# A change to a kernel

A Trainium2 kernel in Tile for eight cores. Each change is traced through the code before it is run; then its result is given, and at the end why.

## The inputs

From the reference program:

~~~python
D_MODEL = 1024
BATCH = 1
SEQ = 1024
DEPTH = 2
GRID_W = 64
CTX_LEN = 256
HEAD_DIM = 64
N_Q_HEADS = 16
N_KV_HEADS = 4
Q_PER_KV = N_Q_HEADS // N_KV_HEADS
D_ATTN = N_Q_HEADS * HEAD_DIM
D_KV = N_KV_HEADS * HEAD_DIM
D_LRU = D_MODEL
LRU_BLOCKS = 16
LRU_BLOCK = D_LRU // LRU_BLOCKS
CONV_W = 4
CONV_PAD_LEFT = 2
LRU_C = 8.0
ROPE_THETA = 10000.0
Q_BLOCK = 128
EPS = 1e-6
D_IN = 2 * D_ATTN + 2 * D_KV + 2 * D_LRU + 2 * D_MODEL
kernel_name = "hybrid_gqa_rglru_dit_trunk"
_drawn_inputs = setup_float32
def setup_float32(seed: int = 0) -> dict:
    key = jax.random.key(0)
    ks = jax.random.split(key, 20)
    def nrm(k, shape, s):
        return jax.random.normal(k, shape, jnp.float32) * s
    a0 = jax.random.uniform(ks[14], (DEPTH, 2, D_LRU), jnp.float32, minval=0.9, maxval=0.999)
    return {
        "x": nrm(ks[0], (BATCH, SEQ, D_MODEL), 1.0),
        "c": nrm(ks[1], (BATCH, D_MODEL), 1.0),
        "ctx": nrm(ks[2], (BATCH, CTX_LEN, D_MODEL), 1.0),
        "c_ctx": nrm(ks[3], (D_MODEL,), 1.0),
        "norm_g": 1.0 + nrm(ks[4], (DEPTH, D_MODEL), 0.05),
        "w_mod": nrm(ks[5], (DEPTH, D_MODEL, 3 * D_MODEL), 0.5 * D_MODEL ** -0.5),
        "b_mod": nrm(ks[6], (DEPTH, 3 * D_MODEL), 0.01),
        "w_in": nrm(ks[7], (DEPTH, D_MODEL, D_IN), D_MODEL ** -0.5),
        "q_norm_g": 1.0 + nrm(ks[8], (DEPTH, HEAD_DIM), 0.05),
        "k_norm_g": 1.0 + nrm(ks[9], (DEPTH, HEAD_DIM), 0.05),
        "conv_w": nrm(ks[10], (DEPTH, CONV_W, D_LRU), CONV_W ** -0.5),
        "conv_b": nrm(ks[11], (DEPTH, D_LRU), 0.01),
        "lru_gate_w": nrm(ks[12], (DEPTH, 2, 2, LRU_BLOCKS, LRU_BLOCK, LRU_BLOCK), LRU_BLOCK ** -0.5),
        "lru_gate_b": nrm(ks[13], (DEPTH, 2, 2, D_LRU), 0.01),
        "lru_lambda": jnp.log(a0) - jnp.log1p(-a0),
        "w_a_out": nrm(ks[15], (DEPTH, D_ATTN, D_MODEL), D_ATTN ** -0.5),
        "w_b_out": nrm(ks[16], (DEPTH, D_LRU, D_MODEL), D_LRU ** -0.5),
        "w_out": nrm(ks[17], (DEPTH, D_MODEL, D_MODEL), D_MODEL ** -0.5),
    }
def setup_float32(seed=0):
    import zlib
    import numpy as np
    out = dict(_drawn_inputs(seed))
    spreads = {}
    factors = {'ctx': 6.576,
     'c_ctx': 3.161,
     'norm_g': 3.872,
     'b_mod': 5.01,
     'q_norm_g': 8.0,
     'k_norm_g': 8.0,
     'conv_b': 8.0,
     'lru_gate_b': 8.0}
    for name, (base, spread) in spreads.items():
        noise = np.random.default_rng([zlib.crc32(name.encode()), seed]).standard_normal(out[name].shape)
        drawn = base * np.exp(spread * noise) if base else spread * noise
        out[name] = __import__('jax').numpy.asarray(drawn.astype(out[name].dtype))
    for name, factor in factors.items():
        out[name] = (out[name] * factor).astype(out[name].dtype)
    return out
def setup_inputs():
    return {k: jnp.asarray(v).astype(jnp.bfloat16) for k, v in setup_float32(0).items()}
~~~

## The kernel

This version passes the check below. Parts that the changes do not touch are left out, as marked.

~~~python
import numpy as np
import concourse.bass as bass
from concourse import mybir
AF = mybir.ActivationFunctionType
OP = mybir.AluOpType
AX = mybir.AxisListType
F32 = mybir.dt.float32
F16 = mybir.dt.float16
BF = mybir.dt.bfloat16
I32 = mybir.dt.int32
G8 = [list(range(8))]
EPS = 1e-6
def input_shard_spec():
    ax = ("core_a", "core_b", "hbm")
    return {"x": (None, ax, None), "ctx": (None, ax, None)}
def _rope_tables():
    freqs = 10000.0 ** (-np.arange(16, dtype=np.float64) / 16)
# ... lines 18 to 24 stand in the diff
        tab[:, t, 1] = np.sin(ang)
    return tab.reshape(128, 512)
def kernel(tc, ins, outs):
    nc = tc.nc
    pid = nc.sync.partition_id()
    kvh = pid // 2
    V, S, P, T = nc.vector, nc.scalar, nc.gpsimd, nc.tensor
# ... lines 32 to 37 left out
    id32_d = nc.inline_tensor(np.eye(128, dtype=np.float32), name="id32c")
# ... lines 39 to 41 left out
    with ExitStack() as st:
        sb = st.enter_context(tc.sbuf_pool(name="sb", bufs=1))
        sb3 = st.enter_context(tc.sbuf_pool(name="sb3", bufs=3))
        sb2 = st.enter_context(tc.sbuf_pool(name="sb2", bufs=2))
        ps_1 = st.enter_context(tc.psum_pool(name="ps_1", bufs=3))
# ... lines 47 to 59 left out
        def weave(*streams):
            for _ in wv(*streams):
                pass
        def pj():
            return ps_p.tile([128, 512], F32, name="pj", tag="pj")
        def s1t():
            return ps_1.tile([128, 512], F32, name="s1", tag="s1")
        def s2t():
            return ps_2.tile([128, 2, 256], F32, name="s2")
        csl = bass.ds(pid * 128, 128)
        prc = sb.tile([16, 128], BF, name="prc")
        pra = sb.tile([22, 128], BF, name="pra")
        prb = sb.tile([22, 128], BF, name="prb")
# ... lines 73 to 81 stand in the diff
        def load_wmod(l):
            wm = ins["w_mod"][l].rearrange("(k p) c -> p k c", p=128)
            return [nc.sync.dma_start(out=wmod[l][:, :, t, :], in_=wm[:, :, bass.ds(pid * 128 + t * 1024, 128)]) for t in range(3)]
        warm = sb.tile([128, 1], F32, name="warm")
# ... lines 86 to 94 stand in the diff
        nc.sync.dma_start(out=pra[0:16, :], in_=ins["norm_g"].rearrange("l (k p) -> (l k) p", p=128))
        def load_cols(l, dep1=None, dep2=None):
            wi = ins["w_in"][l].rearrange("(k p) c -> p k c", p=128)
            wt = sb.tile([128, 8, 384], BF, name="wt")
            wu = sb.tile([128, 8, 256], BF, name="wu")
            def ld(dst, src, dep=None):
# ... lines 101 to 118 stand in the diff
            for src, dep in zip((wi[:, :, 4608:5632], wi[:, :, 5632:6656],
                        ins["w_b_out"][l].rearrange("(k p) c -> p k c", p=128),
                        ins["w_a_out"][l].rearrange("(k p) c -> p k c", p=128),
                        ins["w_out"][l].rearrange("(k p) c -> p k c", p=128)), deps):
                w = sb3.tile([128, 8, 1024], BF, name="big")
# ... lines 124 to 126 left out
        cols = load_cols(0, dep1=True)
# ... lines 128 to 134 left out
        def newton(y, x, shape, tag):
            c = 0.703952253
            t = sb.tile(shape, F32, name=tag)
            V.tensor_scalar(out=t[:].bitcast(I32), in0=x.bitcast(I32), scalar1=1, scalar2=None, op0=OP.arith_shift_right)
            V.tensor_scalar(out=y.bitcast(I32), in0=t[:].bitcast(I32), scalar1=-1.0, scalar2=1595932665.0, op0=OP.mult, op1=OP.add)
            for m, a in ((-1.0, 2.38924456), (-0.5 * c * c * c, 1.5 * c)):
                V.tensor_tensor(out=t[:], in0=y, in1=y, op=OP.mult)
                V.scalar_tensor_tensor(out=t[:], in0=t[:], scalar=m, in1=x, op0=OP.mult, op1=OP.mult)
# ... lines 143 to 151 stand in the diff
        Gm, Sh, Gt = [], [], []
        def rsqrt_norm(xsq):
            p = s1t()
# ... lines 155 to 161 stand in the diff
        def mod_mm(l):
            mp = pj()
            for t in range(3):
                for k in range(8):
                    T.matmul(mp[:, t * 4:t * 4 + 4], lhsT=wmod[l][:, k, t, :], rhs=s4[:, k, :, :], start=k == 0, stop=k == 7)
            ms = sb.tile([128, 3, 2], F32, name=f"ms{l}")
            V.tensor_reduce(out=ms[:], in_=mp[:, 0:12].rearrange("p (t c h) -> p t c h", t=3, c=2), op=OP.add, axis=AX.X)
            V.tensor_tensor(out=ms[:], in0=ms[:], in1=pa[:, 32 + 3 * l:35 + 3 * l].unsqueeze(2).to_broadcast([128, 3, 2]), op=OP.add)
            return ms
        def mod_gather(l, ms):
            with tc.collective(replica_groups=G8, shared_outs=[modall[l][:]], sems=1) as cc:
                inc = cc.remote_dma_broadcast_einops(modall[l][:], ms[:], remote_sem=cc.sems[0], repeat="R p t c -> S p R t c")
                trig = cc.last_trigger
                cc.wait_inc(cc.sems[0], inc, acquire=[modall[l][:]])
            return trig
        def mod_use(l):
            g = sb.tile([128, 8, 2], F32, name=f"gm{l}")
            V.scalar_tensor_tensor(out=g[:], in0=modall[l][:, :, 1, :], scalar=1.0, in1=pa[:, 16 + 8 * l:24 + 8 * l].unsqueeze(2).to_broadcast([128, 8, 2]), op0=OP.add, op1=OP.mult)
            Gm.append(g)
            Sh.append(modall[l][:, :, 0, :])
        def mod_gate(l):
            gt = sb.tile([128, 8, 2], F32, name=f"gt{l}")
            V.tensor_scalar(out=gt[:], in0=modall[l][:, :, 2, :], scalar1=0.25, scalar2=None, op0=OP.mult)
# ... lines 185 to 192 stand in the diff
                cc.wait_inc(cc.sems[0], inc, acquire=[hall[:]])
            return hall, trig
        ET = mybir.EngineType
        order = {ET.PE, ET.DVE, ET.Activation}
        with tc.manual_schedule(engines=order):
            V.memset(ones[:], 1.0)
# ... lines 199 to 216 stand in the diff
            ct = sb.tile([128, 16], F32, name="ct")
            S.activation(ct[:], pa[:, 0:16], AF.Tanh, scale=0.5)
            cs = sb.tile([128, 16], F32, name="cs")
            V.scalar_tensor_tensor(out=cs[:], in0=ct[:], scalar=1.0, in1=pa[:, 0:16], op0=OP.add, op1=OP.mult)
# ... lines 221 to 225 left out
            pa_ps = ps_t.tile([128, 1024], BF, name="tp", tag="s1")
            T.transpose(pa_ps[:, 0:22], pra[:, :], idb[0:22, 0:22])
            V.tensor_copy(pa[:, 16:38], pa_ps[:, 0:22])
            ms0 = mod_mm(0)
            xn = sb.tile([128, 8, 160], F32, name="xn", tag="m1")
            times_rb(xn, xT)
# ... lines 232 to 252 stand in the diff
            after(nc.sync.dma_start(out=lg[b * 64:b * 64 + 64, :, b * 64:b * 64 + 64], in_=ins["lru_gate_w"].rearrange("l d g h i j -> h i (l d g) j")[bass.ds(pid * 2 + b, 1)][0]), trig)
        for i in load_wmod(1):
            after(i, trig)
        big = load_big(0, [trig] * 5)
        after(V.tensor_copy(gqk[:], gqkb[:]), h_last)
        V.tensor_scalar(out=gqk[:, 1, :, :], in0=gqk[:, 1, :, :], scalar1=0.125, scalar2=None, op0=OP.mult)
        def tables(l, eng, eng2):
            A = sb.tile([128, 9, 2, 64], F32, name="tabA")
            B = sb.tile([128, 8, 2, 64], F32, name="tabB")
            ng = sb.tile([128, 2, 64], F32, name="ng")
            eng.tensor_scalar(out=ng[:], in0=gqk[:, :, l, :], scalar1=-1.0, scalar2=0.0, op0=OP.mult, op1=OP.add)
# ... lines 264 to 276 left out
        tab = tables(0, V, P)
        upad = sb.tile([128, 1286], F16, name="upad")
# ... lines 279 to 285 left out
        pb_ps = ps_t.tile([128, 1024], BF, name="tp", tag="s1")
# ... lines 287 to 300 left out
        V.tensor_scalar(out=spb[:], in0=lam, scalar1=-1.0, scalar2=0.0, op0=OP.mult, op1=OP.max)
        V.tensor_tensor(out=spa[:], in0=spa[:], in1=spb[:], op=OP.add)
        V.tensor_scalar(out=spc[:, 0, :], in0=spa[:], scalar1=-4.0, scalar2=None, op0=OP.mult)
        V.tensor_scalar(out=spc[:, 1, :], in0=spa[:], scalar1=2.0, scalar2=None, op0=OP.mult)
        hgb = sb.tile([128, 8], F32, name="hgb")
        V.tensor_scalar(out=hgb[:], in0=pb[:, 10:18], scalar1=0.5, scalar2=None, op0=OP.mult)
        for l in range(2):
            last = l == 1
# ... lines 309 to 322 stand in the diff
            rk = sb.tile([128, 10], F32, name="rk")
            kdT = sb.tile([128, 1280], F16, name="kdT")
            kaT = sb.tile([128, 1280], F16, name="kaT")
            qT = sb.tile([128, 1280], F16, name="qT")
            def tpt():
                return ps_t.tile([128, 1024], F16, name="tp", tag="s1")
            def kvproj(tl):
                nt, i = len(tl), tl[0]
                p = s1t()
                pv = p[:].rearrange("p (t c) -> p t c", c=128)
# ... lines 333 to 356 left out
            def ktrans(tl):
                nt, i = len(tl), tl[0]
                tp = tpt()
                for t in range(nt):
                    T.transpose(tp[:, t * 128:(t + 1) * 128], kat[:, i + t, :], id16[:])
                for t in range(nt):
                    T.transpose(tp[64:128, 512 + t * 128:512 + (t + 1) * 128], kat[:, i + t, 0:64], id16[:])
                S.copy(kaT[:, i * 128:(i + nt) * 128], tp[:, 0:nt * 128])
                S.copy(kdT[64:128, i * 128:(i + nt) * 128], tp[64:128, 512:512 + nt * 128])
            ssq = sb.tile([128, 10, 2], F32, name="ssq")
            qr = sb.tile([128, 10, 2, 64], F32, name="qr", tag="m1")
# ... lines 368 to 377 stand in the diff
                    yield
                qs = pv[:, :, 0:128]
                sq = sb2.tile([128, 4, 64], F32, name="sqk")
                S.activation(sq[:].rearrange("p (t h) d -> p t (h d)", t=2), qs, AF.Square)
# ... lines 382 to 386 left out
                else:
                    t2 = sb2.tile([128, 4, 64], F32, name="t2")
                    for t in range(2):
                        ti = i - 2 + t
# ... lines 391 to 393 left out
                        b6 = tabB[:, ti, 1, :].rearrange("p (x s f) -> p x s f", x=2, s=2)
                        for s in range(2):
# ... lines 396 to 402 stand in the diff
                m = b - a
                rv = sb.tile([128, 4, 2], F32, name="rvq")
                V.tensor_scalar(out=rv[:, 0:m, :], in0=ssq[:, a:b, :], scalar1=1.0 / 64, scalar2=EPS, op0=OP.mult, op1=OP.add)
# ... lines 406 to 408 left out
                yield
                tp = tpt()
                for t in range(m):
                    T.transpose(tp[:, t * 128:(t + 1) * 128], qtok[:, a + t, :, :].rearrange("p h d -> p (h d)"), id16[:])
# ... lines 413 to 420 stand in the diff
            def pass1(tiles, keych):
                for i in tiles:
                    for cn, (k0, kn) in enumerate(keych):
                        pr = (s1t(), s1t())
# ... lines 425 to 432 left out
            def prep2(tiles):
# ... lines 434 to 444 left out
                tp = tpt()
# ... lines 446 to 450 left out
            def fin2(tiles):
                nt = len(tiles)
                W = nt * 128
                tp = tpt()
# ... lines 455 to 463 stand in the diff
                step = 512 // W
                for hd in range(2):
                    ov = None
# ... lines 467 to 484 left out
                    if ov is None:
                        ov = pj()[:, 0:260].rearrange("p (t d) -> p t d", d=65)
# ... lines 487 to 493 left out
            g0, g1, g2 = [2, 3, 4, 5], [6, 7, 8, 9], [0, 1]
            CH = [(0, 256), (256, 512), (768, 512)]
# ... lines 496 to 511 stand in the diff
                p = pj()
                for k in range(8):
# ... lines 514 to 521 stand in the diff
                    p = pj()
                    for j in range(4):
                        o_ = UOFF[cn] - 2 + j
                        T.matmul(p[:, 0:N], lhsT=dconv[:, l * 4 + j, :], rhs=upad[:, o_:o_ + N], start=j == 0, stop=j == 3)
                    S.activation(uc[:, t0:t0 + N], p[:, 0:N], AF.Identity, bias=pb[:, 8 + l:9 + l])
                    yield
            L = {}
            def gates(d):
                if d == 0:
                    L["tr"] = sb.tile([128, 2, 1280], F32, name="tr")
                    L["ti"] = sb.tile([128, 2, 1280], F16, name="ti", tag="ti")
# ... lines 533 to 544 left out
                P.tensor_scalar(out=ti_[:, d, :], in0=ti_[:, d, :], scalar1=1.0, scalar2=1.0, op0=OP.mult, op1=OP.add)
                P.tensor_tensor(out=ti_[:, d, :], in0=ti_[:, d, :], in1=uc[:], op=OP.mult)
                yield
# ... lines 548 to 555 stand in the diff
                    V.tensor_tensor(out=w_[:, d, :], in0=w_[:, d, :], in1=ti_[:, d, :], op=OP.mult)
                    if d == 0:
                        V.tensor_tensor_scan(tr[:, 0, :], a_[:, 0, :], w_[:, 0, :], 0.0, op0=OP.mult, op1=OP.add)
                        yield
                V.tensor_tensor_scan(tr[:, 1, 0:256][:, ::-1], a_[:, 1, 0:256][:, ::-1], w_[:, 1, 0:256][:, ::-1], 0.0, op0=OP.mult, op1=OP.add)
                V.tensor_tensor_scan(tr[:, 1, 256:1280][:, ::-1], a_[:, 1, 256:1280][:, ::-1], w_[:, 1, 256:1280][:, ::-1], tr[:, 1, 0:1], op0=OP.mult, op1=OP.add)
# ... lines 562 to 569 stand in the diff
                    inc = cc.remote_dma_broadcast_einops(dst[:], src[:], remote_sem=cc.sems[0], rearrange="R p S f -> S p R f")
                    trig = cc.last_trigger
                    cc.wait_inc(cc.sems[0], inc, acquire=[dst[:]])
                return trig
            def seq(*gens):
                for g in gens:
                    yield from g
            gmt = sb.tile([128, 16, 160], F16, name="gmt", tag="gmt")
            def gmerge():
# ... lines 579 to 694 stand in the diff
~~~

## The check

Each version is built for the chip and then run in the instruction-level simulator with its race detector on. The run must end, and the outputs must be finite and agree with the reference within bounds. A version can fail by a data race, a semaphore race, a deadlock, NaN or inf, wrong values, a read of memory that it has not written, or a refusal by the build. The simulator fills memory that was never written with NaN and refuses most reads of bytes that still belong to an earlier tile. Tile gives a tile its slot at its first write; tiles of one tag take their slots in the order in which the code first writes them, while other ready work may be reordered; a deadlock over slots is found when the kernel is built.

## Change 1, to the kernel above

~~~diff
--- before.py
+++ after.py
@@ -18,7 +18,7 @@
     p = np.arange(128)
     tab = np.zeros((128, 8, 2, 32), np.float32)
     for t in range(8):
-        rows = 2 * t + p // 64
+        rows = 2 * (2 * (t % 4) + p // 64) + t // 4
         cols = p % 64
         ang = np.concatenate([rows[:, None] * freqs, cols[:, None] * freqs], 1)
         tab[:, t, 0] = np.cos(ang)
@@ -73,9 +73,9 @@
         id32 = sb.tile([128, 128], F32, name="id32")
         id16 = sb.tile([128, 128], F16, name="id16")
         idb = sb.tile([128, 128], BF, name="idb")
-        xin = sb.tile([128, 1024], BF, name="xin", tag="zaA")
+        xin = sb.tile([128, 1024], BF, name="xin", tag="zsB")
         cin = sb.tile([32, 1024], BF, name="cin", tag="zaB")
-        wmod = [sb.tile([128, 8, 3, 128], BF, name=f"wmod{l}", tag="tr" if l == 0 else "a") for l in range(2)]
+        wmod = [sb.tile([128, 8, 3, 128], BF, name=f"wmod{l}", tag="tr" if l == 0 else "ti") for l in range(2)]
         rope = sb.tile([128, 8, 2, 32], F32, name="rope")
         gqk = sb.tile([128, 2, 2, 64], F32, name="gqk")
         gqkb = sb.tile([128, 2, 2, 64], BF, name="gqkb")
@@ -86,9 +86,9 @@
         V.memset(warm[:], 0.0)
         S.activation(warm[:], warm[:], AF.Tanh)
         nc.scalar.dma_start(out=xin[:], in_=ins["x"][0])
+        nc.scalar.dma_start(out=cin[:], in_=ins["ctx"][0])
+        nc.scalar.dma_start(out=id32[:], in_=id32_d[:, :])
         load_wmod(0)
-        nc.scalar.dma_start(out=id32[:], in_=id32_d[:, :])
-        nc.scalar.dma_start(out=cin[:], in_=ins["ctx"][0])
         nc.scalar.dma_start(out=prc[0:8, :], in_=ins["c"][0].rearrange("(k p) -> k p", p=128))
         nc.scalar.dma_start(out=prc[8:16, :], in_=ins["c_ctx"].rearrange("(k p) -> k p", p=128))
         nc.sync.dma_start(out=pra[16:22, :], in_=ins["b_mod"].rearrange("l (t c) -> (l t) c", t=3)[:, csl])
@@ -101,18 +101,18 @@
                 i = nc.sync.dma_start(out=dst, in_=src)
                 if dep is not None:
                     after(i, dep)
-            ld(wt[:, :, 64:128], wi[:, :, bass.ds(kvh * 64 + 1024, 64)])
-            ld(wt[:, :, 0:64], wi[:, :, bass.ds(kvh * 64 + 1280, 64)])
+            ld(wt[:, :, 64:128], wi[:, :, bass.ds(kvh * 64 + 1024, 64)], dep2)
+            ld(wt[:, :, 0:64], wi[:, :, bass.ds(kvh * 64 + 1280, 64)], dep2)
             def rest():
-                ld(wt[:, :, 128:256], wi[:, :, bass.ds(pid * 128, 128)], dep1)
-                ld(wt[:, :, 256:384], wi[:, :, bass.ds(pid * 128 + 1536, 128)], dep1)
+                ld(wt[:, :, 128:256], wi[:, :, bass.ds(pid * 128, 128)], dep2)
+                ld(wt[:, :, 256:384], wi[:, :, bass.ds(pid * 128 + 1536, 128)], dep2)
             def rest2(dep2):
                 ld(wu[:, :, 0:128], wi[:, :, bass.ds(pid * 128 + 2560, 128)], dep2)
                 ld(wu[:, :, 128:256], wi[:, :, bass.ds(pid * 128 + 3584, 128)], dep2)
             if dep1 is None:
                 rest()
-                rest2(None)
-            return wt, wu, rest, rest2
+            rest2(dep2)
+            return wt, wu
         def load_big(l, deps):
             wi = ins["w_in"][l].rearrange("(k p) c -> p k c", p=128)
             ws = []
@@ -143,9 +143,9 @@
                 V.scalar_tensor_tensor(out=y, in0=t[:], scalar=a, in1=y, op0=OP.add, op1=OP.mult)
         ones = sb.tile([128, 128], BF, name="ones")
         xT = sb.tile([128, 8, 160], F32, name="xT0")
-        xsq = sb.tile([128, 8, 160], BF, name="xsq", tag="zsB")
-        rb = sb.tile([128, 160], F32, name="rb")
-        xv = sb.tile([128, 160], F32, name="xv")
+        xsq = sb.tile([128, 8, 160], BF, name="xsq", tag="w")
+        rb = sb.tile([128, 160], F32, name="rb", tag="kdT")
+        xv = sb.tile([128, 160], F32, name="xv", tag="kaT")
         pa = sb.tile([128, 38], F32, name="pa")
         modall = [sb.tile([128, 8, 3, 2], F32, name=f"modall{l}") for l in range(2)]
         s4 = sb.tile([128, 8, 2, 2], F16, name="s4")
@@ -155,7 +155,7 @@
             for k in range(8):
                 T.matmul(p[:, 0:160], lhsT=ones[:], rhs=xsq[:, k, :], start=k == 0, stop=k == 7)
             V.tensor_scalar(out=xv[:], in0=p[:, 0:160], scalar1=1.0 / 1024, scalar2=EPS, op0=OP.mult, op1=OP.add)
-            newton(rb[:], xv[:], [128, 160], "xnt")
+            newton(rb[:], xv[:], [128, 160], "qT")
         def times_rb(out, x):
             for eng, a, b in ((V, 0, 2), (P, 6, 8), (V, 2, 4), (V, 4, 6)):
                 eng.tensor_tensor(out=out[:, a:b, :], in0=x[:, a:b, :], in1=rb[:].unsqueeze(1).to_broadcast([128, b - a, 160]), op=OP.mult)
@@ -185,8 +185,9 @@
             Gt.append(gt)
         def bc32(ap):
             return ap.unsqueeze(2).to_broadcast([128, 8, 32])
-        def send_h(Hown):
-            hall = sb.tile([128, 8, 8, 160], F16, name="hall", tag="hall")
+        def send_h(Hown, hf):
+            w = Hown.shape[2]
+            hall = sb.tile([128, 8, 8, w], F16, name=f"hall{hf}", tag=f"hall{hf}")
             with tc.collective(replica_groups=G8, shared_outs=[hall[:]], sems=1) as cc:
                 inc = cc.remote_dma_broadcast_einops(hall[:], Hown[:], remote_sem=cc.sems[0], repeat="R p k f -> S p R k f")
                 trig = cc.last_trigger
@@ -199,18 +200,15 @@
             V.tensor_copy(idb[:], id32[:])
             xq = [ps_1.tile([128, 1024], BF, name="xq", tag="s1") for _ in range(2)]
             for k in range(8):
-                T.transpose(xq[k // 4][:, (k % 4) * 128:(k % 4 + 1) * 128], xin[:, k * 128:(k + 1) * 128], idb[:])
-            xqv = [x[:, 0:512].rearrange("p (k f) -> p k f", k=4) for x in xq]
-            S.activation(xsq[:, 0:4, 0:128], xqv[0], AF.Square)
-            V.tensor_copy(xT[:, 4:8, 0:128], xqv[1])
-            S.activation(xsq[:, 4:8, 0:128], xqv[1], AF.Square)
-            V.tensor_copy(xT[:, 0:4, 0:128], xqv[0])
-            cq = ps_1.tile([128, 1024], BF, name="xq", tag="s1")
-            for k in range(8):
-                T.transpose(cq[:, k * 32:(k + 1) * 32], cin[:, k * 128:(k + 1) * 128], idb[0:32, 0:32])
-            cqv = cq[:, 0:256].rearrange("p (k f) -> p k f", k=8)
-            S.activation(xsq[:, :, 128:160], cqv, AF.Square)
-            V.tensor_copy(xT[:, :, 128:160], cqv)
+                o = xq[k // 4][:, (k % 4) * 160:(k % 4 + 1) * 160]
+                T.transpose(o[:, 0:64], xin[0:64, k * 128:(k + 1) * 128], idb[0:64, 0:64])
+                T.transpose(o[:, 64:96], cin[:, k * 128:(k + 1) * 128], idb[0:32, 0:32])
+                T.transpose(o[:, 96:160], xin[64:128, k * 128:(k + 1) * 128], idb[64:128, 64:128])
+            xqv = [x[:, 0:640].rearrange("p (k f) -> p k f", k=4) for x in xq]
+            S.activation(xsq[:, 0:4, :], xqv[0], AF.Square)
+            V.tensor_copy(xT[:, 4:8, :], xqv[1])
+            S.activation(xsq[:, 4:8, :], xqv[1], AF.Square)
+            V.tensor_copy(xT[:, 0:4, :], xqv[0])
             pa_ps = ps_t.tile([128, 1024], BF, name="tp", tag="s1")
             T.transpose(pa_ps[:, 0:16], prc[:, :], idb[0:16, 0:16])
             V.tensor_copy(pa[:, 0:16], pa_ps[:, 0:16])
@@ -232,21 +230,23 @@
         mtrig = mod_gather(0, ms0)
         with tc.manual_schedule(engines=order):
             mod_use(0)
-            h = sb.tile([128, 8, 160], F16, name="hown")
-            for k in range(8):
-                if k < 5:
-                    h_last = V.tensor_scalar(out=h[:, k, 0:128], in0=xn[:, k, 0:128], scalar1=Gm[0][:, k, 0:1], scalar2=Sh[0][:, k, 0:1], op0=OP.mult, op1=OP.add)
-                else:
-                    S.activation(h[:, k, 0:128], xn[:, k, 0:128], AF.Identity, scale=Gm[0][:, k, 0:1], bias=Sh[0][:, k, 0:1])
+            hA = sb.tile([128, 8, 96], F16, name="hA")
+            hB = sb.tile([128, 8, 64], F16, name="hB")
             hc_t = sb.tile([128, 8, 32], F32, name="hc_t")
-            P.tensor_tensor(out=hc_t[:], in0=xn[:, :, 128:160], in1=bc32(Gm[0][:, :, 1]), op=OP.mult)
-            P.tensor_tensor(out=h[:, :, 128:160], in0=hc_t[:], in1=bc32(Sh[0][:, :, 1]), op=OP.add)
-        hall, trig = send_h(h)
+            P.tensor_tensor(out=hc_t[:], in0=xn[:, :, 64:96], in1=bc32(Gm[0][:, :, 1]), op=OP.mult)
+            P.tensor_tensor(out=hA[:, :, 64:96], in0=hc_t[:], in1=bc32(Sh[0][:, :, 1]), op=OP.add)
+            for h_, a in ((hA, 0), (hB, 96)):
+                for k in range(8):
+                    if k < 5:
+                        h_last = V.tensor_scalar(out=h_[:, k, 0:64], in0=xn[:, k, a:a + 64], scalar1=Gm[0][:, k, 0:1], scalar2=Sh[0][:, k, 0:1], op0=OP.mult, op1=OP.add)
+                    else:
+                        S.activation(h_[:, k, 0:64], xn[:, k, a:a + 64], AF.Identity, scale=Gm[0][:, k, 0:1], bias=Sh[0][:, k, 0:1])
+        hallA, trig = send_h(hA, 0)
+        hallB, trig = send_h(hB, 1)
         V.tensor_copy(id16[:], id32[:])
         mod_gate(0)
         for dst, src in ((cols[0][:, :, 128:256], 0), (cols[0][:, :, 256:384], 1536)):
             after(nc.sync.dma_start(out=dst, in_=ins["w_in"][0].rearrange("(k p) c -> p k c", p=128)[:, :, bass.ds(pid * 128 + src, 128)]), trig)
-        cols[3](trig)
         lg = sb.tile([128, 8, 128], BF, name="lg")
         V.memset(lg[:], 0.0)
         for b in range(2):
@@ -309,14 +309,25 @@
             tabA, tabB = tab
             wt, wu = cols[0], cols[1]
             wgA, wgB, wb, wa, wo = big
-            n = 128 if last else 160
+            nA = 64 if last else 96
+            n = nA + 64
             i0 = 2 if last else 0
             hcx = sb.tile([128, 8, 256], F16, name="hcx", tag="w")
-            V.tensor_copy(hcx[:].rearrange("p k (r f) -> p k r f", r=8), hall[:, :, :, 128:160].rearrange("p r k f -> p k r f"))
+            V.tensor_copy(hcx[:].rearrange("p k (r f) -> p k r f", r=8), hallA[:, :, :, 64:96].rearrange("p r k f -> p k r f"))
             def htile(i, k):
-                return hall[:, i - 2, k, 0:128] if i >= 2 else hcx[:, k, i * 128:(i + 1) * 128]
+                if i < 2:
+                    return hcx[:, k, i * 128:(i + 1) * 128]
+                return hk[(i - 2) // 4][:, k, (i - 2) % 4 * 128:(i - 2) % 4 * 128 + 128]
+            hk = {}
+            def relay(hf):
+                hk[hf] = t = sb.tile([128, 8, 512], F16, name=f"hk{hf}", tag=("tr", "a")[hf])
+                src = (hallA, hallB)[hf]
+                for k in (0, 4):
+                    V.tensor_copy(t[:, k:k + 4, :].rearrange("p k (r f) -> p k r f", r=8), src[:, :, k:k + 4, 0:64].rearrange("p r k f -> p k r f"))
             def hchunk(cn, k):
-                return hcx[:, k, :] if cn == 0 else hall[:, 4 * (cn - 1):4 * cn, k, 0:128]
+                return hcx[:, k, :] if cn == 0 else (hallA, hallB)[cn - 1][:, :, k, 0:64]
+            def halfview(ap, cn):
+                return ap.rearrange("p (r h f) -> p r h f", r=8, h=2)[:, :, cn - 1, :]
             ssk = sb.tile([128, 10], F32, name="ssk")
             kr = sb.tile([128, 10, 64], F32, name="kr")
             rvk = sb.tile([128, 10], F32, name="rvk")
@@ -368,10 +379,11 @@
             qtok = sb.tile([128, 10, 2, 64], F16, name="qtok", tag="mT")
             qat = sb.tile([128, 10, 2, 128], F16, name="qat")
             sga = sb.tile([128, 10, 128], F16, name="sga")
-            gac = sb.tile([128, 10, 128], F16, name="gac", tag="zsA")
-            def qproj(i):
-                p = pj()
-                pv = p[:].rearrange("p (t c) -> p t c", c=256)
+            def s2f():
+                return s2t()[:].rearrange("p a f -> p (a f)")
+            def qproj(i, pool=pj):
+                p = pool()
+                pv = (p if pool is s2f else p[:]).rearrange("p (t c) -> p t c", c=256)
                 for t in range(2):
                     for k in range(8):
                         T.matmul(pv[:, t, :], lhsT=htile(i + t, k), rhs=wt[:, k, 128:384], start=k == 0, stop=k == 7)
@@ -396,7 +408,7 @@
                             V.tensor_tensor(out=t6[:, :, :, s, :], in0=s6[:, :, :, 1 - s, :], in1=b6[:, :, s, :].unsqueeze(1).to_broadcast([128, 2, 2, 16]), op=OP.mult)
                     P.tensor_tensor(out=qr[:, i:i + 2, :, :].rearrange("p t h d -> p (t h) d"), in0=qr[:, i:i + 2, :, :].rearrange("p t h d -> p (t h) d"), in1=t2[:], op=OP.add)
                 S.activation(sga[:, i:i + 2, :], pv[:, :, 128:256], AF.Tanh, scale=0.5)
-                S.copy(gac[:, i:i + 2, :], pv[:, :, 128:256])
+                V.scalar_tensor_tensor(out=sga[:, i:i + 2, :], in0=sga[:, i:i + 2, :], scalar=1.0, in1=pv[:, :, 128:256], op0=OP.add, op1=OP.mult)
                 yield
             def qfinish(tl):
                 a, b = tl[0], tl[-1] + 1
@@ -413,8 +425,6 @@
                 S.copy(qT[:, a * 128:b * 128], tp[:, 0:m * 128])
                 P.tensor_copy(qat[:, a:b, :, 0:64], qtok[:, a:b, :, :])
                 P.tensor_copy(qat[:, a:b, :, 64:127], qtok[:, a:b, :, 0:63])
-                P.tensor_scalar(out=sga[:, a:b, :], in0=sga[:, a:b, :], scalar1=1.0, scalar2=1.0, op0=OP.mult, op1=OP.add)
-                P.tensor_tensor(out=sga[:, a:b, :], in0=sga[:, a:b, :], in1=gac[:, a:b, :], op=OP.mult)
                 yield
             ztok = sb.tile([128, 10, 128], F16, name="ztok")
             nm = sb.tile([128, 10, 3, 2], F32, name="nm")
@@ -455,9 +465,9 @@
                 for t, i in enumerate(tiles):
                     T.transpose(tp[:, t * 128:(t + 1) * 128], ztok[:, i, :], id16[:])
                 if tiles[0] >= 2:
-                    V.tensor_copy(zsA[:, tiles[0] - 2:tiles[0] - 2 + nt, 0:128], tp[:, 0:W].rearrange("p (t f) -> p t f", f=128))
+                    V.tensor_copy(zsA[tiles[0] // 6][:, :, 0:64], tp[:, 0:W].rearrange("p (r f) -> p r f", f=64))
                 else:
-                    V.tensor_copy(zsA[:, :, 128:160], tp[:, 0:256].rearrange("p (r f) -> p r f", f=32))
+                    V.tensor_copy(zsA[0][:, :, 64:96], tp[:, 0:256].rearrange("p (r f) -> p r f", f=32))
             def pass2(tiles, nk, qf):
                 nt = len(tiles)
                 W = nt * 128
@@ -496,16 +506,18 @@
             UOFF = [2, 261, 773]
             uc = sb.tile([128, 1280], F16, name="uc")
             sgb = sb.tile([128, 1280], F16, name="sgb")
-            gbc = sb.tile([128, 1280], F16, name="gbc", tag="zsB")
             c0 = 256 if last else 0
             def uproj(cn):
                 t0, N = CH[cn]
-                p = pj()
+                p = s2f()
                 for k in range(8):
                     T.matmul(p[:, 0:N], lhsT=wu[:, k, 0:128], rhs=hchunk(cn, k), start=k == 0, stop=k == 7)
                     if k == 3:
                         yield
-                S.copy(upad[:, UOFF[cn]:UOFF[cn] + N], p[:, 0:N])
+                if cn == 0:
+                    S.copy(upad[:, 2:258], p[:, 0:256])
+                else:
+                    S.copy(halfview(upad[:, 261:1285], cn), p.rearrange("p (r f) -> p r f", f=64))
                 yield
             def gbproj(cn):
                 t0, N = CH[cn]
@@ -514,8 +526,9 @@
                     T.matmul(p[:, 0:N], lhsT=wu[:, k, 128:256], rhs=hchunk(cn, k), start=k == 0, stop=k == 7)
                     if k == 3:
                         yield
-                S.activation(sgb[:, t0:t0 + N], p[:, 0:N], AF.Tanh, scale=0.5)
-                S.copy(gbc[:, t0:t0 + N], p[:, 0:N])
+                sg, pv = (sgb[:, 0:256], p[:, 0:256]) if cn == 0 else (halfview(sgb[:, 256:1280], cn), p[:].rearrange("p (r f) -> p r f", f=64))
+                S.activation(sg, pv, AF.Tanh, scale=0.5)
+                V.scalar_tensor_tensor(out=sg, in0=sg, scalar=1.0, in1=pv, op0=OP.add, op1=OP.mult)
                 yield
             def conv():
                 for cn, (t0, N) in enumerate(CH):
@@ -548,8 +561,6 @@
             def lru_tail():
                 tr, ti_, a_ = L["tr"], L["ti"], L["a"]
                 w_ = sb.tile([128, 2, 1280], F16, name="w", tag="w")
-                P.tensor_scalar(out=sgb[:, c0:], in0=sgb[:, c0:], scalar1=1.0, scalar2=1.0, op0=OP.mult, op1=OP.add)
-                P.tensor_tensor(out=sgb[:, c0:], in0=sgb[:, c0:], in1=gbc[:, c0:], op=OP.mult)
                 for d in range(2):
                     V.scalar_tensor_tensor(out=w_[:, d, :], in0=a_[:, d, :], scalar=1.0, in1=tr[:, d, :], op0=OP.add, op1=OP.mult)
                     yield
@@ -562,8 +573,9 @@
                 yield
                 V.tensor_tensor(out=tr[:, 0, c0:], in0=tr[:, 0, c0:], in1=tr[:, 1, c0:], op=OP.add)
                 if not last:
-                    V.tensor_tensor(out=zsB[:, :, 128:160], in0=tr[:, 0, 0:256].rearrange("p (r f) -> p r f", r=8), in1=sgb[:, 0:256].rearrange("p (r f) -> p r f", r=8), op=OP.mult)
-                V.tensor_tensor(out=zsB[:, :, 0:128], in0=tr[:, 0, 256:].rearrange("p (r f) -> p r f", r=8), in1=sgb[:, 256:].rearrange("p (r f) -> p r f", r=8), op=OP.mult)
+                    V.tensor_tensor(out=zsB[:, :, 64:96], in0=tr[:, 0, 0:256].rearrange("p (r f) -> p r f", r=8), in1=sgb[:, 0:256].rearrange("p (r f) -> p r f", r=8), op=OP.mult)
+                for cn in (1, 2):
+                    V.tensor_tensor(out=zsB[:, :, (0, nA)[cn - 1]:][:, :, 0:64], in0=halfview(tr[:, 0, 256:], cn), in1=halfview(sgb[:, 256:], cn), op=OP.mult)
                 yield
             def a2a(dst, src):
                 with tc.collective(replica_groups=G8, shared_outs=[dst[:]], sems=1) as cc:
@@ -579,116 +591,170 @@
                 for c in range(0, 16, 2):
                     p = pj()
                     for e in range(2):
-                        for k in range(8):
-                            T.matmul(p[:, e * n:e * n + n], lhsT=(wgA if c < 8 else wgB)[:, k, (c % 8 + e) * 128:(c % 8 + e + 1) * 128], rhs=h[:, k, 0:n], start=k == 0, stop=k == 7)
+                        for o, w_, h_ in ((0, nA, hA), (nA, 64, hB)):
+                            for k in range(8):
+                                T.matmul(p[:, e * n + o:e * n + o + w_], lhsT=(wgA if c < 8 else wgB)[:, k, (c % 8 + e) * 128:(c % 8 + e + 1) * 128], rhs=h_[:, k, 0:w_], start=k == 0, stop=k == 7)
                     S.activation(gmt[:, c:c + 2, 0:n], p[:, 0:2 * n].rearrange("p (e f) -> p e f", e=2), AF.Tanh, scale=0.5)
                     yield
             def run(*gens):
                 for _ in seq(*gens):
                     pass
-            if last:
-                run(gmerge())
-            for tl in (g0, g1, g2):
+            zsA = [sb.tile([128, 8, w], F16, name=f"zsA{hf}", tag=f"zsA{hf}") for hf, w in ((0, nA), (1, 64))]
+            zaA = [sb.tile([128, 8, w], F16, name=f"zaA{hf}", tag=f"zaA{hf}") for hf, w in ((0, nA), (1, 64))]
+            zsB = sb.tile([128, 8, n], F16, name="zsB", tag="zsB")
+            zaB = sb.tile([128, 8, n], F16, name="zaB", tag="zaB")
+            M = {}
+            COL = ((0, nA), (nA, n))
+            def yb():
+                M["m1"] = m1 = sb.tile([128, 8, 160], F16, name="m1h", tag="mT")
+                M["mT"] = sb.tile([128, 8, 160], F16, name="mT", tag="uc")
+                for c0_, c1_ in ((0, 3), (3, 6), (6, 8)):
+                    p = pj()
+                    pv = p[:, 0:(c1_ - c0_) * n].rearrange("p (c f) -> p c f", f=n)
+                    for c in range(c0_, c1_):
+                        for k in range(8):
+                            T.matmul(pv[:, c - c0_, :], lhsT=wb[:, k, c * 128:(c + 1) * 128], rhs=zaB[:, k, :], start=k == 0, stop=k == 7)
+                    V.scalar_tensor_tensor(out=m1[:, c0_:c1_, 0:n], in0=gmt[:, 8 + c0_:8 + c1_, 0:n], scalar=1.0, in1=pv, op0=OP.add, op1=OP.mult)
+                    yield
+            def ya(hf):
+                a, b = COL[hf]
+                m1, mT = M["m1"], M["mT"]
+                for g in range(2):
+                    p = pj()
+                    pv = p[:, 0:4 * (b - a)].rearrange("p (c f) -> p c f", c=4)
+                    for c in range(4):
+                        for k in range(8):
+                            T.matmul(pv[:, c, :], lhsT=wa[:, k, (4 * g + c) * 128:(4 * g + c + 1) * 128], rhs=zaA[hf][:, k, :], start=k == 0, stop=k == 7)
+                    c4 = slice(4 * g, 4 * g + 4)
+                    m2 = sb2.tile([128, 4, 96], F16, name="m2")
+                    V.scalar_tensor_tensor(out=m2[:, :, 0:b - a], in0=gmt[:, c4, a:b], scalar=1.0, in1=pv, op0=OP.add, op1=OP.mult)
+                    V.tensor_tensor(out=mT[:, c4, a:b], in0=m1[:, c4, a:b], in1=m2[:, :, 0:b - a], op=OP.add)
+                    yield
+            def bcl(ap, w, m=4):
+                return ap.unsqueeze(2).to_broadcast([128, m, w])
+            def wo_h(hf, out):
+                a, b = COL[hf]
+                w = b - a
+                x0 = 96 * hf
+                mT = M["mT"]
+                xsq = sb.tile([128, 8, w], BF, name=f"xsq{hf}", tag=f"zsA{hf}")
+                xn = sb.tile([128, 8, w], F32, name=f"xn{hf}", tag=("qat", "rope")[hf])
+                parts = [(0, 64, 0)] + ([(64, 96, 1)] if hf == 0 else [])
+                for g in range(2):
+                    p = pj()
+                    pv = p[:, 0:4 * w].rearrange("p (c f) -> p c f", c=4)
+                    c4 = slice(4 * g, 4 * g + 4)
+                    for c in range(4):
+                        for k in range(8):
+                            T.matmul(pv[:, c, :], lhsT=wo[:, k, (4 * g + c) * 128:(4 * g + c + 1) * 128], rhs=mT[:, k, a:b], start=k == 0, stop=k == 7)
+                    for c in range(4):
+                        for u, v, q in parts:
+                            xo = xT[:, 4 * g + c, x0 + u:x0 + v]
+                            V.scalar_tensor_tensor(out=xo, in0=pv[:, c, u:v], scalar=Gt[0][:, 4 * g + c, q:q + 1], in1=xo, op0=OP.mult, op1=OP.add)
+                    S.activation(xsq[:, c4, :], xT[:, c4, x0:x0 + w], AF.Square)
+                    for u, v, q in parts:
+                        P.tensor_tensor(out=xn[:, c4, u:v], in0=xT[:, c4, x0 + u:x0 + v], in1=bcl(Gm[1][:, c4, q], v - u), op=OP.mult)
+                    yield
+                p = s1t() if hf == 0 else pj()
+                for k in range(8):
+                    T.matmul(p[:, 0:w], lhsT=ones[:], rhs=xsq[:, k, :], start=k == 0, stop=k == 7)
+                xv_ = sb.tile([128, w], F32, name=f"xv{hf}")
+                rb_ = sb.tile([128, w], F32, name=f"rb{hf}")
+                V.tensor_scalar(out=xv_[:], in0=p[:, 0:w], scalar1=1.0 / 1024, scalar2=EPS, op0=OP.mult, op1=OP.add)
+                newton(rb_[:], xv_[:], [128, w], f"xnt{hf}")
+                yield
+                for eng, u, v in ((V, 0, 2), (P, 6, 8), (V, 2, 4), (V, 4, 6)):
+                    eng.tensor_tensor(out=xn[:, u:v, :], in0=xn[:, u:v, :], in1=rb_[:].unsqueeze(1).to_broadcast([128, v - u, w]), op=OP.mult)
+                h_ = sb.tile([128, 8, w], F16, name=("hA", "hB")[hf])
+                if hf == 0:
+                    P.tensor_tensor(out=h_[:, :, 64:96], in0=xn[:, :, 64:96], in1=bc32(Sh[1][:, :, 1]), op=OP.add)
+                for k in range(8):
+                    if k in (2, 4, 6, 7):
+                        S.activation(h_[:, k, 0:64], xn[:, k, 0:64], AF.Identity, bias=Sh[1][:, k, 0:1])
+                    else:
+                        V.tensor_scalar(out=h_[:, k, 0:64], in0=xn[:, k, 0:64], scalar1=Sh[1][:, k, 0:1], scalar2=None, op0=OP.add)
+                out.append((h_,) + send_h(h_, hf))
+                yield
+            def xgate():
+                M["xg"] = xg = sb.tile([128, 3, 512], F32, name="xg", tag="a")
+                for q in range(3):
+                    p = pj()
+                    for k in range(8):
+                        o = p[(k // 4) * 64:(k // 4) * 64 + 64, (k % 4) * 128:(k % 4 + 1) * 128]
+                        if q < 2:
+                            T.transpose(o, xT[:, k, 96 * q:96 * q + 64], id32[:])
+                        else:
+                            T.matmul(o, lhsT=Gt[1][:, k, 0:1].to_broadcast([128, 64]), rhs=id32[:], start=True, stop=True)
+                    S.copy(xg[:, q, :], p[:])
+                    yield
+            def wo_out(hf):
+                a, b = COL[hf]
+                mT, xg = M["mT"], M["xg"]
+                p = pj()
+                for k in range(8):
+                    for e in range(2):
+                        T.matmul(p[e * 64:e * 64 + 64, :], lhsT=mT[:, k, a:b], rhs=wo[:, k, e * 512:(e + 1) * 512], start=k == 0, stop=k == 7)
+                tmp = sb.tile([128, 512], F32, name="otmp", tag="qat")
+                V.tensor_tensor(out=tmp[:], in0=p[:], in1=xg[:, 2, :], op=OP.mult)
+                oown = sb.tile([128, 512], BF, name=f"oown{hf}", tag=f"zsA{hf}")
+                V.tensor_tensor(out=oown[:], in0=tmp[:], in1=xg[:, hf, :], op=OP.add)
+                oall = sb.tile([128, 8, 512], BF, name=f"oall{hf}", tag=f"hall{hf}")
+                with tc.collective(replica_groups=G8, shared_outs=[oall[:]], sems=1) as cc:
+                    inc = cc.remote_dma_broadcast_einops(oall[:], oown[:], remote_sem=cc.sems[0], repeat="R p f -> S p R f")
+                    cc.wait_inc(cc.sems[0], inc, acquire=[oall[:]])
+                ov = outs[0][0].rearrange("(r h f) c -> h f r c", h=2, f=64)[hf]
+                for e in range(2):
+                    (nc.sync if e == 0 else nc.scalar).dma_start(out=ov[:, :, e * 512:(e + 1) * 512], in_=oall[e * 64:e * 64 + 64, :, :])
+                yield
+            relay(0)
+            run(uproj(1), uproj(0))
+            for tl in (g2, g0):
                 kvproj(tl)
-            run(qproj(2), qproj(4))
-            for tl in (g0, g1, g2):
+            run(qproj(2, s2f), qproj(4, s2f), qfinish(g0))
+            for tl in (g2, g0):
                 ktrans(tl)
-            run(qfinish(g0), uproj(1), uproj(2), uproj(0))
+            relay(1)
+            run(uproj(2))
+            kvproj(g1)
+            ktrans(g1)
             p1g0, p1g1 = pass1(g0, kch), pass1(g1, kch)
             if not last:
                 ms1 = mod_mm(1)
             qf_g1 = qfinish(g1)
-            weave((p1g0, 12), (seq(qproj(6), qproj(8), islice(qf_g1, 1), conv(), gates(0), gates(1)), 24))
+            weave((p1g0, 12), (seq(conv(), qproj(6), qproj(8), gates(0), islice(qf_g1, 1), gates(1)), 24))
             run(qf_g1)
             S.activation(L["tr"][:], L["tr"][:], AF.Sqrt, scale=0.25)
             qf0 = prep2(g0)
-            side = [gbproj(1)] + ([] if last else [qproj(0), qfinish(g2), gbproj(0)]) + [gbproj(2)]
-            weave((pass2(g0, 10, qf0), 20), (p1g1, 12), (seq(*side), 4 if last else 11))
             if not last:
                 mod_gather(1, ms1)
                 mod_use(1)
                 mod_gate(1)
-                tab = tables(1, P, P)
-            zsA = sb.tile([128, 8, n], F16, name="zsA", tag="zsA")
-            zsB = sb.tile([128, 8, n], F16, name="zsB", tag="zsB")
-            zaA = sb.tile([128, 8, n], F16, name="zaA", tag="zaA")
-            zaB = sb.tile([128, 8, n], F16, name="zaB", tag="zaB")
-            qf1 = prep2(g1)
-            p2g1 = pass2(g1, 10, qf1)
-            side = [(lru_tail(), 6)]
+            side = [gbproj(1), gbproj(2)]
             if not last:
                 def ctx_attn():
                     yield from pass1(g2, [(0, 256)])
                     yield from pass2(g2, 2, prep2(g2))
-                    fin2(g2)
-                side += [(ctx_attn(), 4), (gmerge(), 8)]
-            weave((p2g1, 20), *side)
+                side = [gbproj(1), gbproj(0), gbproj(2), qproj(0), qfinish(g2), ctx_attn()]
+            weave((pass2(g0, 10, qf0), 20), (p1g1, 12), (lru_tail(), 6), (seq(*side), 4 if last else 15), (gmerge(), 8))
+            if not last:
+                tab = tables(1, P, P)
+                fin2(g2)
             fin2(g0)
             a2a(zaB, zsB)
+            ztrig = a2a(zaA[0], zsA[0])
+            qf1 = prep2(g1)
+            if not last:
+                cols = load_cols(1, dep2=ztrig)
+                nxt = []
+                side = seq(yb(), ya(0), wo_h(0, nxt))
+            else:
+                side = seq(xgate(), yb(), ya(0), wo_out(0))
+            weave((pass2(g1, 10, qf1), 20), (side, 9))
             fin2(g1)
-            ztrig = a2a(zaA, zsA)
-            m1 = sb.tile([128, 8, 160], F32, name="m1")
-            def yb():
-                for c in range(8):
-                    p = pj()
-                    for k in range(8):
-                        T.matmul(p[:, 0:n], lhsT=wb[:, k, c * 128:(c + 1) * 128], rhs=zaB[:, k, :], start=k == 0, stop=k == 7)
-                    V.scalar_tensor_tensor(out=m1[:, c, 0:n], in0=gmt[:, 8 + c, 0:n], scalar=1.0, in1=p[:, 0:n], op0=OP.add, op1=OP.mult)
-                    yield
-            run(yb())
-            mT = sb.tile([128, 8, 160], F16, name="mT", tag="mT")
-            for c in range(8):
-                p = pj()
-                for k in range(8):
-                    T.matmul(p[:, 0:n], lhsT=wa[:, k, c * 128:(c + 1) * 128], rhs=zaA[:, k, :], start=k == 0, stop=k == 7)
-                m2 = sb2.tile([128, 160], F32, name="m2")
-                V.scalar_tensor_tensor(out=m2[:, 0:n], in0=gmt[:, c, 0:n], scalar=1.0, in1=p[:, 0:n], op0=OP.add, op1=OP.mult)
-                V.tensor_tensor(out=mT[:, c, 0:n], in0=m1[:, c, 0:n], in1=m2[:, 0:n], op=OP.add)
+            a2a(zaA[1], zsA[1])
             if not last:
-                xsq = sb.tile([128, 8, 160], BF, name="xsq", tag="zsB")
-                xn = sb.tile([128, 8, 160], F32, name="xn", tag="m1")
-                for c in range(8):
-                    p = pj()
-                    for k in range(8):
-                        T.matmul(p[:, 0:160], lhsT=wo[:, k, c * 128:(c + 1) * 128], rhs=mT[:, k, :], start=k == 0, stop=k == 7)
-                    V.scalar_tensor_tensor(out=xT[:, c, 0:128], in0=p[:, 0:128], scalar=Gt[0][:, c, 0:1], in1=xT[:, c, 0:128], op0=OP.mult, op1=OP.add)
-                    V.scalar_tensor_tensor(out=xT[:, c, 128:160], in0=p[:, 128:160], scalar=Gt[0][:, c, 1:2], in1=xT[:, c, 128:160], op0=OP.mult, op1=OP.add)
-                    S.activation(xsq[:, c, :], xT[:, c, :], AF.Square)
-                    P.tensor_scalar(out=xn[:, c, 0:128], in0=xT[:, c, 0:128], scalar1=Gm[1][:, c, 0:1], scalar2=0.0, op0=OP.mult, op1=OP.add)
-                    P.tensor_scalar(out=xn[:, c, 128:160], in0=xT[:, c, 128:160], scalar1=Gm[1][:, c, 1:2], scalar2=0.0, op0=OP.mult, op1=OP.add)
-                cols = load_cols(1)
-                rsqrt_norm(xsq)
-                times_rb(xn, xn)
-                h = sb.tile([128, 8, 160], F16, name="hown")
-                P.tensor_tensor(out=h[:, :, 128:160], in0=xn[:, :, 128:160], in1=bc32(Sh[1][:, :, 1]), op=OP.add)
-                for k in range(8):
-                    if k in (2, 4, 6, 7):
-                        S.activation(h[:, k, 0:128], xn[:, k, 0:128], AF.Identity, bias=Sh[1][:, k, 0:1])
-                    else:
-                        V.tensor_scalar(out=h[:, k, 0:128], in0=xn[:, k, 0:128], scalar1=Sh[1][:, k, 0:1], scalar2=None, op0=OP.add)
-                hall, trig = send_h(h)
-                big = load_big(1, [ztrig, ztrig, trig, trig, trig])
+                run(ya(1), wo_h(1, nxt))
+                (hA, hallA, _), (hB, hallB, trig) = nxt
+                big = load_big(1, [trig] * 5)
             else:
-                oown = sb.tile([128, 1024], BF, name="oown", tag="ztok")
-                oall = sb.tile([128, 2, 8, 512], BF, name="oall", tag="hall")
-                xg = sb.tile([128, 2, 1024], F32, name="xg", tag="a")
-                for b in range(2):
-                    p = pj()
-                    p2 = pj()
-                    for e in range(4):
-                        k = b * 4 + e
-                        T.transpose(p[:, e * 128:(e + 1) * 128], xT[:, k, 0:128], id32[:])
-                        T.matmul(p2[:, e * 128:(e + 1) * 128], lhsT=Gt[1][:, k, 0:1].to_broadcast([128, 128]), rhs=id32[:], start=True, stop=True)
-                    S.copy(xg[:, 0, b * 512:(b + 1) * 512], p[:])
-                    S.copy(xg[:, 1, b * 512:(b + 1) * 512], p2[:])
-                for b in range(2):
-                    p = pj()
-                    for k in range(8):
-                        T.matmul(p[:], lhsT=mT[:, k, 0:128], rhs=wo[:, k, b * 512:(b + 1) * 512], start=k == 0, stop=k == 7)
-                    tmp = sb.tile([128, 512], F32, name="otmp", tag="qat")
-                    V.tensor_tensor(out=tmp[:], in0=p[:], in1=xg[:, 1, b * 512:(b + 1) * 512], op=OP.mult)
-                    V.tensor_tensor(out=oown[:, b * 512:(b + 1) * 512], in0=tmp[:], in1=xg[:, 0, b * 512:(b + 1) * 512], op=OP.add)
-                    with tc.collective(replica_groups=G8, shared_outs=[oall[:, b, :, :]], sems=1) as cc:
-                        inc = cc.remote_dma_broadcast_einops(oall[:, b, :, :], oown[:, b * 512:(b + 1) * 512], remote_sem=cc.sems[0], repeat="R p f -> S p R f")
-                        cc.wait_inc(cc.sems[0], inc, acquire=[oall[:, b, :, :]])
-                    (nc.sync if b == 0 else nc.scalar).dma_start(out=outs[0][0].rearrange("(r p) c -> p r c", p=128)[:, :, b * 512:(b + 1) * 512], in_=oall[:, b, :, :])
+                run(ya(1), wo_out(1))
~~~

### Trace

1. Hunks in order.
- Rope: new row formula.
- Tags: `xin` to "zsB", `wmod[1]` to "ti", `xsq` to "w", `rb`/`xv`/newton's `t` to "kdT"/"kaT"/"qT".
- Loads: DMA order changes; `load_cols` takes `dep2` and returns two items.
- Entry: transposes go into two `xq` banks with 160 columns per k (64 x, 32 ctx, 64 x).
- `hown` splits into `hA` (96) and `hB` (64), sent to `hall0` and `hall1`.
- `relay` fills `hk[0]` (tag "tr") and `hk[1]` (tag "a"); `hchunk` and `htile` are rewritten and `halfview` is added.
- `qproj` and `gbproj` apply the gate on Vector straight from PSUM; `gac` and `gbc` go.
- `uproj` uses `s2f`.
- `zsA`/`zaA` split by half.
- `lru_tail` loses its two gate operations on `sgb`.
- Tail: `yb`, `ya`, `wo_h`, `xgate`, `wo_out`; `lru_tail` and `gmerge` join the first `pass2` weave.

2. Token order. `hk[0]` column r*64+f holds token 128r+f, and `hk[1]` holds 128r+64+f. Tile t, partition p gives r = 2(t%4)+p//64 and half t//4, so the grid row is 2r+half. The table has `2 * (2 * (t % 4) + p // 64) + t // 4`. For t=5, p=70: r=3, half 1, row 7; the table gives 2*(2+1)+1=7. `tiles[0] // 6` gives 0 for 2 and 1 for 6. Consistent.

3. Entry transposes. The largest end in an `xq` bank is 640 bf16, 1280 bytes, within 2 KiB. Operands start at partitions 0 and 64, and `idb[64:128, 64:128]` is the matching identity block. Columns 64:96 are ctx, as `hA[:, :, 64:96]` expects. Nothing wrong here.

4. Tags "tr", "a", "ti". `wmod[0]` is read by `mod_mm(0)` before `relay(0)`. `hk[0]` is read only through `htile`, by `kvproj(g0)`, `qproj(2)`, `qproj(4)`, all before `gates(0)` makes `tr`. `hk[1]` is read by `kvproj(g1)`, `qproj(6)`, `qproj(8)`, placed before `gates(0)` in the `seq`. `wmod[1]` is read by `mod_mm(1)` before that weave. The orders agree.

5. Tag "w", layer 0. `hcx` is read by `gbproj(0)` and `qproj(0)`, now traced in the same weave as `lru_tail`, whose first step writes `w_` in the same one-slot tag. Does this make a cycle? `w_` must wait for those matmuls. They need `wu`, `wt`, `hcx` and `pj` banks; the evacuations of those banks write `sgb`, `sga` and `qr`. `lru_tail` takes no PSUM and nothing on that chain reads `w_`. Outside `manual_schedule` other ready Vector work may pass the held one. The code shows no cycle.

6. `sgb`: who writes it before the first read? `gbproj(cn)` has two segments. The first runs k 0..3 and yields at `if k == 3`; the second ends with
`S.activation(sg, pv, AF.Tanh, scale=0.5)` and `V.scalar_tensor_tensor(out=sg, ...)`, then yields. So `gbproj(1)` writes at side step 2, and in layer 1, where `side = [gbproj(1), gbproj(2)]`, `gbproj(2)` writes at side step 4.
`lru_tail`: step 1 is the `w_` product for d=0; step 2 the multiply and the scan; step 3 the product for d=1; step 4 the multiply and two reverse scans, to the yield after them; step 5 the addition and
`V.tensor_tensor(out=zsB..., in1=halfview(sgb[:, 256:], cn), op=OP.mult)` for cn 1 and 2.
Formerly every `gbproj` ran in an earlier weave than `lru_tail`; that separation is gone.

7. How does the weave interleave? The body of `wv` is left out, but the numbers read as step counts: `gmerge` has 8 yields and carries 8; `pass1` over 4 tiles and 3 chunks carries 12; two `gbproj` have 4 yields and carry 4. Proportional progress is the natural reading.
Layer 0: `(seq(*side), 15)` with `gbproj(1), gbproj(0), gbproj(2)` first. The last write is step 6, begun at 5/15 = 0.33; `lru_tail` step 5 begins at 4/6 = 0.67. The writes come first.
Layer 1: `(seq(*side), 4)`. `gbproj(2)`'s writing step 4 begins at 3/4 = 0.75; `lru_tail` step 5 begins at 4/6 = 0.67. Measured at step ends it is 4/4 against 5/6. Driven by the 20 steps of `pass2`, step 5 falls due near 14 to 17 and side step 4 near 16 to 20. Under each of these rules the read is traced first.

8. Consequence in layer 1. `sgb` is a fresh tile of each `for l` iteration, in a pool with `bufs=1`. At the read, `gbproj(1)` has written only the h=0 half of columns 256:1280. The cn=2 trip reads the h=1 half, 512 columns that this tile has never had written; its slot still holds layer 0's values there. Tile tracks dependencies in traced order, so `gbproj(2)`'s write is placed behind the read as a write after read. No reordering rescues it.
The bytes belong to the earlier `sgb` tile, and the simulator refuses such a read before any output comparison.

9. In-place gate legality. `sg` is F16 SBUF and `pv` F32 PSUM, one PSUM input; the PSUM page of the Trainium skill allows one tensor input from PSUM for a VectorE instruction. It is legal. The dropped `sga` operations on GpSimd are matched by the new one in `qproj`, ahead of its readers.

10. `wo_out`: eight k steps alternate e=0 and e=1 in one bank, with outputs at partitions 0:64 and 64:128. Does the second `start` clear the first group? The PSUM page says clearing is per bank and 32-partition quadrant, and these groups share no quadrant. The suspicion falls.

11. Tail reuse. `xsq0` takes "zsA0" after `a2a(zaA[0], zsA[0])` has read it. `xn0` takes "qat" at 3072 bytes against 5120. `xn1` takes "rope", whose table is last read by `tables(1, P, P)`, traced earlier. `hA` of layer 1 follows `gmerge`'s reads, and `hall0` follows `gbproj(1)`. `load_cols(1)` rewrites `wt` and `wu` after all their layer 0 readers are traced. `oall` (8192 bytes) fits both hall tags. `yb` uses 3*160 = 480 columns of a bank.

12. Weighing. The only break found is the layer 1 read of the h=1 half of `sgb` in `lru_tail` step 5, ahead of `gbproj(2)`'s write. It follows from the traced order, so it holds on every schedule provided `wv` paces by the given counts. The slot wait of step 5 is a lesser risk. The forecast is a refused read of an earlier tile's bytes; stale finite values would be the alternative if that check missed it.

Verdict before the run: it reads memory that it has not written, or goes out of bounds (chance of passing: 22 in 100).

### Result

The version failed with a data race.

~~~text
concourse.bass_interp.WorkerRaceCondition: Worker process crashed during simulation: 1 (exit code 1), 2 (exit code 1), 4 (exit code 1), 5 (exit code 1), 6 (exit code 1), 7 (exit code 1)
Worker 1 raised bass_rust.PsumBankConflict: PSUM bank conflict (core 0): PE WRITE(xq_169) and the earlier PE WRITE(xq_169) both use PSUM bank 0, partitions 0-31, and nothing orders them: the earlier instruction is PE instruction #2 and engine PE is only synchronized with PE instructions through #0. PSUM collision: two Tensor Engine matmuls from different row tiles (stationary operands at SBUF partitions 0 and 64, tiling mode 64x128) write the same PSUM bank quadrant (partitions 0-127 and 0-127) without ordering. The PE array runs different row tiles of one tiling mode concurrently; on trn2 thi [cut]
Prior Instruction I-171 :  PE Matmult wait:S[DVE_88]>=10 out=[dt.bfloat16@xq_169_set:[[1024, 128], [1, 64]]] in=[dt.bfloat16@idb_122_set:[[128, 64], [1, 64]], dt.bfloat16@xin_123_set:[[1024, 64], [1, 128]]] start_tensor_calc=True stop_tensor_calc=True is_transpose=True tile_size=(64, 128) tile_position=(0, 0) ldweights=False  layer=timed_kernel
Current Instruction I-173 :  PE Matmult out=[dt.bfloat16@xq_169_set+96:[[1024, 128], [1, 64]]] in=[dt.bfloat16@idb_122_set+8256:[[128, 64], [1, 64]], dt.bfloat16@xin_123_set+65536:[[1024, 64], [1, 128]]] start_tensor_calc=True stop_tensor_calc=True is_transpose=True tile_size=(64, 128) tile_position=(64, 0) ldweights=False  layer=timed_kernel
Prior Instruction Traceback:
File "kernel.py", line 204, in kernel
T.transpose(o[:, 0:64], xin[0:64, k * 128:(k + 1) * 128], idb[0:64, 0:64])
Current Instruction Traceback:
File "kernel.py", l
~~~

## Trying a fix

The message names two PE writes of `xq_169` in bank 0: `T.transpose(o[:, 0:64], xin[0:64, ...])` at tile_position (0, 0), then one at offset 96 reading `xin` and `idb` from partition 64, at (64, 0). The later traceback is cut. Both are 64x128 row tiles, may run concurrently and write all 128 partitions; Tile gives only queue order. The third transpose line of the change's entry loop set it off. A repair can keep one row tile per bank: full-height `xin` transposes, `cin` in its own bank, and the 64/32/64 layout made at evacuation. `wo_out` and `xgate` split columns, not rows. Separately, trace steps 6 to 8 show layer 1 likely reading `sgb` before `gbproj(2)` writes; a larger pacing count should trace the write first.

~~~diff
--- before.py
+++ after.py
@@ -201,13 +201,17 @@
             xq = [ps_1.tile([128, 1024], BF, name="xq", tag="s1") for _ in range(2)]
             for k in range(8):
-                o = xq[k // 4][:, (k % 4) * 160:(k % 4 + 1) * 160]
-                T.transpose(o[:, 0:64], xin[0:64, k * 128:(k + 1) * 128], idb[0:64, 0:64])
-                T.transpose(o[:, 64:96], cin[:, k * 128:(k + 1) * 128], idb[0:32, 0:32])
-                T.transpose(o[:, 96:160], xin[64:128, k * 128:(k + 1) * 128], idb[64:128, 64:128])
-            xqv = [x[:, 0:640].rearrange("p (k f) -> p k f", k=4) for x in xq]
-            S.activation(xsq[:, 0:4, :], xqv[0], AF.Square)
-            V.tensor_copy(xT[:, 4:8, :], xqv[1])
-            S.activation(xsq[:, 4:8, :], xqv[1], AF.Square)
-            V.tensor_copy(xT[:, 0:4, :], xqv[0])
+                T.transpose(xq[k // 4][:, (k % 4) * 128:(k % 4 + 1) * 128], xin[:, k * 128:(k + 1) * 128], idb[:])
+            xqv = [x[:, 0:512].rearrange("p (k f) -> p k f", k=4) for x in xq]
+            for xd, xs in ((0, 0), (96, 64)):
+                S.activation(xsq[:, 0:4, xd:xd + 64], xqv[0][:, :, xs:xs + 64], AF.Square)
+                V.tensor_copy(xT[:, 4:8, xd:xd + 64], xqv[1][:, :, xs:xs + 64])
+                S.activation(xsq[:, 4:8, xd:xd + 64], xqv[1][:, :, xs:xs + 64], AF.Square)
+                V.tensor_copy(xT[:, 0:4, xd:xd + 64], xqv[0][:, :, xs:xs + 64])
+            cq = ps_1.tile([128, 1024], BF, name="xq", tag="s1")
+            for k in range(8):
+                T.transpose(cq[:, k * 32:(k + 1) * 32], cin[:, k * 128:(k + 1) * 128], idb[0:32, 0:32])
+            cqv = cq[:, 0:256].rearrange("p (k f) -> p k f", k=8)
+            S.activation(xsq[:, :, 64:96], cqv, AF.Square)
+            V.tensor_copy(xT[:, :, 64:96], cqv)
             pa_ps = ps_t.tile([128, 1024], BF, name="tp", tag="s1")
             T.transpose(pa_ps[:, 0:16], prc[:, :], idb[0:16, 0:16])
@@ -736,5 +740,5 @@
                     yield from pass2(g2, 2, prep2(g2))
                 side = [gbproj(1), gbproj(0), gbproj(2), qproj(0), qfinish(g2), ctx_attn()]
-            weave((pass2(g0, 10, qf0), 20), (p1g1, 12), (lru_tail(), 6), (seq(*side), 4 if last else 15), (gmerge(), 8))
+            weave((pass2(g0, 10, qf0), 20), (p1g1, 12), (lru_tail(), 6), (seq(*side), 8 if last else 15), (gmerge(), 8))
             if not last:
                 tab = tables(1, P, P)
~~~

Each entry bank is now written from one row-tile position, as in the passing kernel, and the three tiles fit the three slots of `ps_1`. The evacuations cover columns 0:64, 64:96 and 96:160 once each. With count 8, side step 4 begins at 3/8, before `lru_tail` step 5 at 4/6, if `wv` paces proportionally. The remaining risk is a later fault in the new tail, such as a slot cycle or a collective race, which the early stop hid. Chance of passing: 66 in 100.

The patched version was refused by the build.

~~~text
(Matmult: I-3474)Source Kernel "test_kernel:timed_kernel"File "kernel.py",line 689 [INTERNAL_ERROR] [NCC_IBIR151] PSUM partition on transpose matrix multiplication outputs must be 0, got partition 64 instead! - Please open a support ticket at https:/issues/new. You may also be able to obtain more information using the 'XLA_IR_DEBUG' and 'XLA_HLO_DEBUG' environment variables.
~~~

### A second try, on top of the first

The run shows the PSUM conflict gone: the simulator no longer stops at the entry. A second fault that it hid now shows, in the build. Counted through the patched file, line 689 is `T.transpose(o, xT[:, k, 96 * q:96 * q + 64], id32[:])` in `xgate`. For k of 4 to 7, `o` starts at partition `(k // 4) * 64`, which is 64, and the build wants 0 for this transpose. `ktrans` already transposes F16 to partition 64 in a version that built, so the refusal likely concerns the F32 form. The repair must still put channel blocks 4 to 7 on partitions 64:128. A plain F32 matmul against `id32` gives the same `xT` transpose and matches the `q == 2` branch, so `xg` keeps its layout for both halves.

~~~diff
--- before.py
+++ after.py
@@ -687,5 +687,5 @@
                         o = p[(k // 4) * 64:(k // 4) * 64 + 64, (k % 4) * 128:(k % 4 + 1) * 128]
                         if q < 2:
-                            T.transpose(o, xT[:, k, 96 * q:96 * q + 64], id32[:])
+                            T.matmul(o, lhsT=xT[:, k, 96 * q:96 * q + 64], rhs=id32[:], start=True, stop=True)
                         else:
                             T.matmul(o, lhsT=Gt[1][:, k, 0:1].to_broadcast([128, 64]), rhs=id32[:], start=True, stop=True)
~~~

With `lhsT` of 64 columns and the 128-column identity, the output is 64 by 128, the shape of `o`, and no transpose flag remains for the refused rule. Each output is complete after one matmul, so clearing bits in the same quadrants loses nothing. The risk is that the build also refuses F32 matmuls at partition 64, which the `q == 2` branch already issues, or that a later tail fault appears in simulation. Chance of passing: 70 in 100.

The patched version passed the check.

The final pass bears out that the row-tile conflict is cured and that the F32 matmul form builds; it was not run on a chip. The second message came from the build, so it alone did not show "the PSUM conflict gone". "`cin` in its own bank" is not a need: `cin` also starts at partition 0. The patch gives up the shared evacuation: ten operations in place of four, eight for the two halves of the `xin` columns and two for `cin`. The count 8 rests on the left-out `wv` and was not tested alone.

## Why change 1 failed

The rule that decides the entry fault is that different row tiles may not access one PSUM bank at the same time; it stands in the message and on the PSUM page of the Trainium skill. Disjoint columns do not help. Before the change each entry transpose took its operands from partition 0, so one row-tile start served every bank.

The second fault has its rule in the build's message: the output of the transpose in `xgate` must start at PSUM partition 0. The old tail turned all 128 columns of an `xT` block at once, so its F32 output started there. The F16 transposes of `ktrans` build at partition 64, so the rule does not meet every transpose; that the dtype decides is a likely reading. The matmul against `id32` carries no transpose flag.

A chip is exposed to the first hazard: the PSUM page measured two row tiles in one bank and quadrant raising error 1004 at four or more fp32 columns, and silently wrong sums at one or two. Those were matmul sums; this transpose pair is not run on a chip.

The trace in hindsight. Step 3 went wrong. It noted that "Operands start at partitions 0 and 64" and closed with "Nothing wrong here" on bank size and identity block, without asking whether two TensorE writes to disjoint columns of one bank are safe. The printed pair of transposes, with the PSUM page's row-tile rule, showed the conflict before the run. Step 10 tested two column tiles, the permitted case, and never turned to row tiles. Step 12 therefore forecast the wrong failure.

Step 1 only listed `xgate`, and no later step checked its transposes to partition 64, which the build refuses. The passing kernel's `ktrans` made such an output look ordinary.

Steps 6 to 8 named a possible further fault: the layer 1 read of `sgb` in `lru_tail` ahead of `gbproj(2)`'s write. The runs do not settle it. The patched version raises the layer 1 side count from 4 to 8, so on step 7's reading side step 4 begins at 3/8 = 0.375, before 4/6 = 0.67. The old count with the other two faults cured is not run.

To carry over. Where an edit splits a transpose or matmul so that operands start at different SBUF partitions, check that the resulting row tiles write different PSUM banks or that more than queue order keeps their writes apart in time, since disjoint columns of one bank do not keep them apart; where it moves a transpose's output off partition 0, check that the build takes that form.
